# A change to a kernel

A Trainium2 kernel in raw Bass. Each change is traced through the code before it is run; then its result is given, and at the end why.

## The inputs

From the reference program:

~~~python
D_MODEL = 1024
BATCH = 1
SEQ = 256
DEPTH = 1
DEC_BATCH = 8
DEC_SEQ = 1
PAST_LEN = 2048
PAGE_SIZE = 128
N_META = 16
D_POOL = D_MODEL // 2
N_POOL_GROUPS = 4
POOL_GROUP = D_POOL // N_POOL_GROUPS
POOL_WINDOWS = (2, 4, 8, 16)
POOL_BUF = max(POOL_WINDOWS) - 1
D_CONV = D_MODEL // 2
CONV_WIDTH = 3
CONV_BUF = CONV_WIDTH - 1
D_IN_PROJ = D_POOL + 3 * D_CONV + 2 * D_MODEL
N_EXPERTS = 32
TOP_K = 4
D_FF = D_MODEL
SWIGLU_LIMIT = 7.0
SWIGLU_ALPHA = 1.702
MOE_BLOCK = 128
RMS_EPS = 1e-5
kernel_name = 'hybrid_pool_shortconv_moe_step'
_drawn_inputs = setup_inputs
def setup_inputs(seed: int = 0) -> dict:
    key = jax.random.key(seed)
    ks = jax.random.split(key, 24)
    n = jax.random.normal
    f32 = jnp.float32
    return {
        'x_prompt': n(ks[0], (BATCH, SEQ, D_MODEL), f32),
        'x_sample': n(ks[1], (DEC_BATCH, DEC_SEQ, D_MODEL), f32),
        'state_pool': n(ks[2], (DEPTH, DEC_BATCH, POOL_BUF, D_POOL), f32),
        'state_conv': n(ks[3], (DEPTH, DEC_BATCH, CONV_BUF, D_CONV), f32),
        'meta_tokens': n(ks[4], (N_META, D_MODEL), f32),
        'g_mix': 1.0 + 0.01 * n(ks[5], (DEPTH, D_MODEL), f32),
        'w_in': n(ks[6], (DEPTH, D_MODEL, D_IN_PROJ), f32) * D_MODEL ** -0.5,
        'w_pool_grp': n(ks[7], (DEPTH, N_POOL_GROUPS, POOL_GROUP, POOL_GROUP), f32) * POOL_GROUP ** -0.5,
        'pool_scale': 1.0 + 0.02 * n(ks[8], (DEPTH, D_POOL), f32),
        'w_pool_up': n(ks[9], (DEPTH, D_POOL, D_MODEL), f32) * D_POOL ** -0.5,
        'w_conv': n(ks[10], (DEPTH, CONV_WIDTH, D_CONV), f32) * CONV_WIDTH ** -0.5,
        'w_conv_out': n(ks[11], (DEPTH, D_CONV, D_MODEL), f32) * D_CONV ** -0.5,
        'w_o': n(ks[12], (DEPTH, D_MODEL, D_MODEL), f32) * D_MODEL ** -0.5,
        'g_ffn': 1.0 + 0.01 * n(ks[13], (DEPTH, D_MODEL), f32),
        'w_router': n(ks[14], (DEPTH, D_MODEL, N_EXPERTS), f32) * D_MODEL ** -0.5,
        'b_router': 0.01 * n(ks[15], (DEPTH, N_EXPERTS), f32),
        'w_gu': n(ks[16], (DEPTH, N_EXPERTS, D_MODEL, 2 * D_FF), f32) * D_MODEL ** -0.5,
        'b_gu': 0.01 * n(ks[17], (DEPTH, N_EXPERTS, 2 * D_FF), f32),
        'w_down': n(ks[18], (DEPTH, N_EXPERTS, D_FF, D_MODEL), f32) * D_FF ** -0.5,
        'b_down': 0.01 * n(ks[19], (DEPTH, N_EXPERTS, D_MODEL), f32),
        'g_final': 1.0 + 0.01 * n(ks[20], (D_MODEL,), f32),
    }
def setup_inputs(seed=0):
    import zlib
    import numpy as np
    out = dict(_drawn_inputs(seed))
    spreads = {}
    factors = {'b_gu': 8.0, 'b_down': 8.0, 'g_final': 5.868}
    for name, (base, spread) in spreads.items():
        noise = np.random.default_rng([zlib.crc32(name.encode()), seed]).standard_normal(out[name].shape)
        drawn = base * np.exp(spread * noise) if base else spread * noise
        out[name] = __import__('jax').numpy.asarray(drawn.astype(out[name].dtype))
    for name, factor in factors.items():
        out[name] = (out[name] * factor).astype(out[name].dtype)
    return out
~~~

## The kernel

This version passes the check below. Parts that the changes do not touch are left out, as marked.

~~~python
from contextlib import ExitStack
import concourse.bass as bass
from concourse import mybir
ALU = mybir.AluOpType
ACT = mybir.ActivationFunctionType
AXX = mybir.AxisListType.X
F32 = mybir.dt.float32
F32R = mybir.dt.float32r
BF16 = mybir.dt.bfloat16
I32 = mybir.dt.int32
U32 = mybir.dt.uint32
P = 128
D = 1024
KT = D // P
HALF = 512
CH = HALF // P
META, PROMPT, SAMPLE = 16, 256, 8
TOK = PROMPT + SAMPLE
COLS = META + TOK
# ... lines 20 to 23 left out
SLOTS = 64
ROUNDS = -(-TOK // SLOTS)
# ... lines 26 to 31 left out
WIN_SLOTS = 6
LAST_BANKS = (6, 0, 2)
NCHUNK = 32
WARM = (16, 2, 2, 6)
EW = E + 8 - TOPK
# ... lines 37 to 43 stand in the diff
def build(nc, x_prompt, x_sample, state_pool, state_conv, meta_tokens, g_mix, w_in, w_pool_grp, pool_scale,
          w_pool_up, w_conv, w_conv_out, w_o, g_ffn, w_router, b_router, w_gu, b_gu, w_down, b_down, g_final,
          y_prompt, y_sample, new_pool_prompt, new_conv_prompt, new_pool_sample, new_conv_sample):
    with ExitStack() as ctx:
        def sb(name, shape, dt=F32):
            return ctx.enter_context(nc.sbuf_tensor(name, shape, dt))
        def sem(name):
            return ctx.enter_context(nc.semaphore(name))
        with nc.sbuf_tensor("win_low", [P, WIN_SLOTS, 2 * D], F32R) as win_low, \
                nc.sbuf_tensor("win_high", [P, 2, 2 * D], F32R) as win_high, \
                nc.sbuf_tensor("h_high", [P, KT, COLS], F32R) as h_high, \
                nc.sbuf_tensor("values", [P, 10880 - KT * COLS], F32), \
                nc.sbuf_tensor("cb_high", [P, CH, TOK], F32R) as cb_high, \
                nc.sbuf_tensor("pa_low", [P, CH, TOK], F32R) as pa_low, \
                nc.sbuf_tensor("cb_low", [P, CH, TOK], F32R) as cb_low, \
                nc.sbuf_tensor("between", [P, 14336 - 10880 - 3 * CH * TOK], F32), \
                nc.sbuf_tensor("pa_high", [P, CH, TOK], F32R) as pa_high, \
                nc.sbuf_tensor("end_of_ring", [P, 8 * 2 * D - 14336 - CH * TOK], F32), \
                nc.sbuf_tensor("h_low", [P, KT, COLS], F32R) as h_low, \
# ... lines 63 to 71 stand in the diff
        bias_gu = sb("bias_gu", [P, E, 2, CH, 2])
        ident = sb("ident", [P, P])
        slot_no = sb("slot_no", [P, 2 * SLOTS])
        pick = sb("pick", [P, NT, SLOTS], BF16)
        pick_first = sb("pick_first", [P, SLOTS])
        first_scale = sb("first_scale", [P, 1])
        pick_twice = sb("pick_twice", [P, NT, 2 * SLOTS])
        XgT = sb("XgT", [P, KT, SLOTS])
        with nc.sbuf_tensor("junk", [P, 2 * NT * P], BF16) as junk, \
                nc.sbuf_tensor("before_spread", [P, NT * P], F32) as before_spread:
            pass
# ... lines 83 to 86 left out
        actT = sb("actT", [P, CH, 2, SLOTS])
        with nc.sbuf_tensor("rest_high", [P, HALF], F32) as rest_high, \
                nc.sbuf_tensor("rest_low", [P, HALF], F32) as rest_low:
            pass
        y_high = sb("y_high", [P, HALF], F32R)
        y_low = sb("y_low", [P, HALF], F32R)
# ... lines 93 to 97 left out
        PS = ctx.enter_context(nc.psum_tensor("PS", [P, 8, HALF], F32))
        hgu = work[:, 0:1024]
        sig = work[:, 1024:1536]
        act_last = work[:, HALF:2 * HALF].rearrange("p (j h s) -> p j h s", j=CH, h=2)
# ... lines 102 to 105 left out
        scr_a = work[:, 1568:1840]
# ... lines 107 to 115 left out
        gatesT = low[:, 6656:10880].rearrange("p (k t) -> p k t", t=TOK)
# ... lines 117 to 119 left out
        mT = low[:, 14336:16384].rearrange("p (k t) -> p k t", t=PROMPT)
# ... lines 121 to 126 left out
        g_mix_all = low[:, 15360:15360 + D]
# ... lines 128 to 131 left out
        samp_second = sb("samp_second", [SAMPLE, D], BF16)
        XN1 = low[:, 10880:13952].rearrange("p (t n) -> p t n", t=NT)
        samp_stage = work[0:SAMPLE, 0:D]
# ... lines 135 to 156 left out
        sought = route(1, NT * 8).rearrange("p (t e) -> p t e", e=8)
        exs = route(1, NT)
        most = route(1, 1)
# ... lines 160 to 167 stand in the diff
        pool_high = by_rows(win_low[:, 4:6, :])
        conv_out = by_rows(gu_ring[:, 0:2, :])
        conv_low = by_rows(win_low[:, 0:2, :])
# ... lines 171 to 178 left out
        wo_landed = [sem(f"wo_landed{h}") for h in range(2)]
# ... lines 180 to 210 left out
        pa_split = sem("pa_split")
        cb_rounded = sem("cb_rounded")
        cb_split = sem("cb_split")
# ... lines 214 to 219 stand in the diff
        samp_staged = sem("samp_staged")
        resid = sem("resid")
        x2_turned = sem("x2_turned")
# ... lines 223 to 226 left out
        pick_early = sem("pick_early")
        scale_ready = sem("scale_ready")
        logits_done = sem("logits_done")
        shifted = sem("shifted")
        exped = sem("exped")
        mask_ready = sem("mask_ready")
# ... lines 233 to 284 left out
        def _(sp):
            sp.dma_start(Y[:, 0, :], x_prompt[0, 0:P, :]).then_inc(x_landed[0], 16)
            sp.dma_start(g_mix_all, g_mix.to_broadcast([P, D])).then_inc(gmix_landed, 16)
# ... lines 288 to 295 left out
            for b in range(NCHUNK // 2):
                if b >= WIN_SLOTS:
                    sp.wait_ge(z_done, 2 * (b - WIN_SLOTS) + 2)
                sp.dma_start(gu_ring[:, b % WIN_SLOTS, :].rearrange("p (k n) -> p k n", k=KT),
# ... lines 300 to 308 left out
            def load_wo(h):
                sp.dma_start(wo_half[h], w_o[0].rearrange("(k p) n -> p k n", p=P)[:, :, HALF * h:HALF * h + HALF]
                             ).then_inc(wo_landed[h], 16)
            def load_row(e, parity, k):
                m, r = divmod(k, 2)
                sp.dma_start(gu_ring[:, KT * parity + k, :],
                             w_gu[0, e, 2 * P * m:2 * P * m + 2 * P, :].rearrange("(p r) n -> p r n", r=2)[:, r, :]
                             ).then_inc(gu_landed[CH * parity + m], 16)
            def load_gu(e, parity, m):
                src = w_gu[0, bass.ds(e, 1), 2 * P * m:2 * P * m + 2 * P, :].rearrange("a (p r) n -> (a p) (r n)", r=2)
                sp.dma_start(gu_ring[:, KT * parity + 2 * m:KT * parity + 2 * m + 2, :].rearrange("p s n -> p (s n)"),
                             src).then_inc(gu_landed[CH * parity + m], 16)
            def load_down(e, h, dynamic):
                rows = slice(HALF * h, HALF * h + HALF)
                src = w_down[0, bass.ds(e, 1), rows, :].rearrange("a (p j) n -> (a p) (j n)", j=CH) \
                    if dynamic else w_down[0, e, rows, :].rearrange("(p j) n -> p (j n)", j=CH)
# ... lines 325 to 340 stand in the diff
            sp.wait_ge(mixed, 8)
# ... lines 342 to 350 stand in the diff
                    sp.wait_ge(down_used, 4 * i + (2 * h - 2))
                    load_down(e, h, True)
            def item_gu(i, e, parity):
# ... lines 354 to 391 left out
            for q in range(CH):
                h, j = q // 2, 2 * (q % 2)
                sp.dma_start(down_last[:, 2 * q:2 * q + 2, :],
                             w_down[0, E - 1, HALF * h:HALF * h + HALF, :].rearrange("(p j) n -> p j n", j=CH
                                                                                     )[:, j:j + 2, :]
                             ).then_inc(last_landed[q], 16)
            sp.dma_start(g_fin_all, g_final.rearrange("(a n) -> a n", a=1).to_broadcast([P, D])
# ... lines 399 to 406 left out
        def _(pool):
# ... lines 408 to 410 left out
            nc.gpsimd.iota(scr_a.bitcast(I32)[:, 0:2 * SLOTS], pattern=[[0, 2], [1, SLOTS]], base=0,
                           channel_multiplier=0).then_inc(consts, 1)
            pool.wait_ge(consts, 4)
            nc.gpsimd.memset(table[:, :, NT:2 * NT], 0.0).then_inc(consts, 1)
            nc.gpsimd.affine_select(out=ident[:], in_=ident[:], compare_op=ALU.not_equal, fill=1.0, base=0,
                                    pattern=[[-1, P]], channel_multiplier=1).then_inc(consts, 1)
# ... lines 417 to 422 stand in the diff
            act.dma_start(Y[0:SAMPLE, 2, :], x_sample[:, 0, :]).then_inc(x_landed[2], 16)
            act.dma_start(Y[SAMPLE:SAMPLE + META, 2, :], meta_tokens).then_inc(x_landed[2], 16)
# ... lines 425 to 429 left out
            for t in range(NT):
                rows = slice(0, P if t < 2 else SAMPLE + META)
# ... lines 432 to 434 left out
                nc.scalar.activation(stat[rows, 2, t:t + 1], stat[rows, 0, t:t + 1], ACT.Sqrt, scale=1.0 / D,
                                     bias=eps[rows, :]).then_inc(rooted, 1)
            def by_chunk(block, half):
                return block.rearrange("p (k n) -> p k n", k=KT)[:, :, P * half:P * half + P]
            def round_half(half):
                act.wait_ge(win_landed[0], 16)
                nc.scalar.activation(by_chunk(win_high[:, 0, :], half), by_chunk(gu_ring[:, 0, :], half),
                                     ACT.Copy).then_inc(win_rounded, 1)
            def round_block(b):
# ... lines 444 to 446 left out
                nc.scalar.activation(win_high[:, b % 2, :], gu_ring[:, b % WIN_SLOTS, :],
                                     ACT.Copy).then_inc(win_rounded, 1)
            def round_up(half):
                act.wait_ge(up_landed, 16)
                nc.scalar.activation(pool_high[:, 2 * half:2 * half + 2, :], pool_up[:, 2 * half:2 * half + 2, :],
                                     ACT.Copy).then_inc(up_rounded, 1)
            def round_convout(half):
                act.wait_ge(convout_landed, 16)
                nc.scalar.activation(conv_high[:, 2 * half:2 * half + 2, :], conv_out[:, 2 * half:2 * half + 2, :],
                                     ACT.Copy).then_inc(convout_rounded, 1)
            def keep_z(n):
                if n < 12:
                    dst, cols = ((uT, COLS), (cT, COLS), (bT, TOK))[n // 4]
                    act.wait_ge(z_done, n + 1)
                    nc.scalar.activation(dst[:, n % 4, :], PS[:, n % 4, 0:cols], ACT.Copy).then_inc(z_kept, 1)
                elif n >= 16:
                    act.wait_ge(z_done, n + 1)
                    nc.scalar.activation(gatesT[:, n - 16, :], PS[:, n % 4, 0:TOK], ACT.Sigmoid).then_inc(z_kept, 1)
            for n, (high, turned) in enumerate(zip(h_pieces(h_high), turned_pieces())):
# ... lines 466 to 468 left out
                nc.scalar.activation(high, turned, ACT.Copy).then_inc(h_rounded, 1)
# ... lines 470 to 474 left out
            for b in range(NCHUNK // 2):
# ... lines 476 to 481 left out
                if b == 12:
                    round_up(0)
                    act.wait_ge(pa_ready, 4)
                    nc.scalar.activation(pa_high[:], paT, ACT.Copy).then_inc(pa_rounded, 1)
                if b == 13:
                    round_up(1)
                    nc.scalar.activation(cb_high[:], cbT, ACT.Copy).then_inc(cb_rounded, 1)
# ... lines 489 to 496 left out
                if b == 10:
                    act.wait_ge(tails_turned, 2)
                    nc.scalar.activation(tail_u[0:PBUF + SAMPLE, :], PS[0:PBUF + SAMPLE, 5, :],
                                         ACT.Copy).then_inc(tails_kept, 1)
                    nc.scalar.activation(tail_cv[0:CBUF + SAMPLE, :], PS[0:CBUF + SAMPLE, 6, :],
                                         ACT.Copy).then_inc(tails_kept, 1)
# ... lines 503 to 505 left out
                                  ).then_inc(stored, 16)
                    act.dma_start(new_conv_prompt[0, 0], tail_cv[0:CBUF, :]).then_inc(stored, 16)
# ... lines 508 to 513 stand in the diff
                nc.scalar.activation(samp_stage[:, 256 * q:256 * q + 256], PS[32 * q:32 * q + SAMPLE, 4, 0:256],
                                     ACT.Copy).then_inc(samp_staged, 1)
            def root(n, t, squares):
                rows = slice(0, P if t < 2 else SAMPLE)
# ... lines 518 to 520 left out
            def half_squares(n, t, h):
                rows = slice(0, P if t < 2 else SAMPLE)
                if h:
                    act.wait_ge(meaned, 1 + ORDER.index(t))
                nc.scalar.activation(junk[rows, 0:HALF], Y[rows, t, HALF * h:HALF * h + HALF], ACT.Square,
                                     accum_out=stat[rows, 0, t:t + 1]).then_inc(squared, 1)
                if h:
                    act.wait_ge(squared, NT + n + 1)
                    nc.scalar.activation(stat[rows, 2, t:t + 1], stat[rows, 0, t:t + 1], ACT.Sqrt, scale=1.0 / D,
                                         bias=stat[rows, 1, t:t + 1]).then_inc(rooted, 1)
            def part(n, t, h):
                rows = slice(0, P if t < 2 else SAMPLE)
                cols = slice(HALF * h, HALF * h + HALF)
                dst = XP[:, t, cols] if t < 2 else XP[0:SAMPLE, 6, cols]
                nc.scalar.activation(dst, Y[rows, t, cols], ACT.Copy, scale=stat[rows, 3, t:t + 1]
                                     ).then_inc(first_part, 1)
            def next_part(n, t, h):
                rows = slice(0, P if t < 2 else SAMPLE)
                cols = slice(HALF * h, HALF * h + HALF)
                dst = XP[:, 2 + t, cols] if t < 2 else XP[PARTS_AT[1]:PARTS_AT[1] + SAMPLE, 6, cols]
                nc.scalar.activation(dst, rests[(t, h)][rows, :], ACT.Copy).then_inc(second_part, 1)
            def keep_turned(n, t, h):
                act.wait_ge(x2_turned, n + 1)
                if t < 2:
                    nc.scalar.activation(x2T[:, CH * h:CH * h + CH, P * t:P * t + P],
                                         PS[:, TURN_BANKS[t][h], :].rearrange("p (k t) -> p k t", k=CH),
                                         ACT.Copy).then_inc(x2_kept, 1)
                else:
                    nc.scalar.activation(x2T[:, :, 2 * P:TOK],
                                         PS[:, 4, 0:KT * SAMPLE].rearrange("p (k t) -> p k t", k=KT),
                                         ACT.Copy).then_inc(x2_kept, 1)
# ... lines 552 to 575 stand in the diff
                next_part(2 + h, 0, h)
            act.wait_ge(resid, 5)
            half_squares(5, 1, 1)
# ... lines 579 to 586 left out
            def back(i, way=spread, gate=slot_gate, bank=4):
                act.wait_ge(spread_turned, i + 1)
                nc.scalar.activation(way[:].rearrange("p t s -> p (t s)"), PS[:, bank, 0:NT * P],
                                     ACT.Copy).then_inc(spread_ready, 1)
                nc.scalar.activation(gate[:], PS[:, bank, NT * P:NT * P + 1], ACT.Copy).then_inc(spread_ready, 1)
            def high(i, gate=slot_gate, bank=4):
                act.wait_ge(down_used, 4 * i + 4)
                act.wait_ge(spread_ready, 2 * i + 2)
                nc.scalar.activation(y_high[:], PS[:, bank, :], ACT.Copy, scale=gate[:]).then_inc(high_ready, 1)
            def sigmoid(i):
                act.wait_ge(g_ready, i + 1)
                nc.scalar.activation(sig, hgu[:, 0:HALF], ACT.Sigmoid, scale=ALPHA).then_inc(sig_ready, 1)
            def keep_gate(i, first, before=0):
# ... lines 600 to 604 left out
                nc.scalar.activation(hgu[:, 0:HALF], PS[:, 0, :], ACT.Copy).then_inc(gate_kept, 1)
# ... lines 606 to 613 left out
            for t in range(NT):
                cols = P if t < 2 else SAMPLE
                nc.scalar.activation(GT[t][:, 0:cols], PS[0:E, 4, P * t:P * t + cols], ACT.Copy).then_inc(gt_kept, 1)
# ... lines 617 to 633 left out
        def _(pe):
            mm = nc.tensor.matmul
# ... lines 636 to 670 left out
            for n in range(NCHUNK):
# ... lines 672 to 708 left out
                if n == 23:
# ... lines 710 to 712 left out
                    for g in range(CH):
                        mm(PS[:, 4 + g, 0:TOK], grp[:, g, :], pmT[:, g, :], start=True, stop=True
                           ).then_inc(grp_done, 1)
            def branch(n, m, weights, values):
                parts = tuple(zip(weights, values))
                for k in range(CH):
                    for part, (w, x) in enumerate(parts):
                        last = mm(PS[:, 4 + n % 4, 0:TOK], w[:, k, P * m:P * m + P], x[:, k, :],
# ... lines 721 to 726 left out
            for m in range(KT):
                if m >= 4:
                    pe.wait_ge(gated, m - 3)
                branch(m, m, (pool_high, pool_high, pool_low), (pa_high, pa_low, pa_high)).then_inc(pooled, 1)
# ... lines 731 to 734 left out
            for m in range(KT):
                if m < 4:
                    pe.wait_ge(gated, m + 5)
# ... lines 738 to 747 stand in the diff
                m, q = divmod(k, 2)
                return Y[0:rows, t, 2 * P * m:2 * P * m + 2 * P].rearrange("t (p r) -> t r p", r=2)[:, q, :]
            def turn_samples():
# ... lines 751 to 754 left out
            def turn_rows(t, h):
                for k in range(CH):
                    last = nc.tensor.transpose(PS[:, TURN_BANKS[t][h], P * k:P * k + P], by_row(P, t, CH * h + k),
                                               ident[:])
                last.then_inc(x2_turned, 1)
            def route_rows(t, ks=range(KT)):
                rows = P if t < 2 else SAMPLE
                for k in ks:
                    last = mm(PS[0:rows, LOGIT_BANKS[t], E * t:E * t + E], x2T[:, k, P * t:P * t + rows], wr[:, k, :],
                              start=(k == 0), stop=(k == KT - 1))
                if ks[-1] == KT - 1:
                    last.then_inc(logits_done, 1)
            def count(at, lhsT, t, start, stop):
                return mm(PS[:, RANK_BANKS[at] if at < NT else COUNT_BANK, E * at:E * at + E], lhsT, mask_small[:, t, :], start=start, stop=stop)
# ... lines 769 to 819 stand in the diff
            def gather_parts(k, parts, first, final):
                m, q = divmod(k, 2)
                for n, (part, t) in enumerate(parts):
                    last = mm(PS[:, 5, SLOTS * k:SLOTS * k + SLOTS],
# ... lines 824 to 827 left out
            pe.wait_ge(pick_early, 2)
# ... lines 829 to 831 left out
            pe.wait_ge(mask_ready, 3)
# ... lines 833 to 837 left out
            for k in range(KT):
                last = mm(PS[:, 5, SLOTS * k:SLOTS * k + SLOTS], by_row(P, 1, k), pick_first[:], start=False,
# ... lines 840 to 842 left out
            def turn_gates():
                pe.wait_ge(mask_ready, 4)
# ... lines 845 to 847 left out
                last.then_inc(gt_turned, 1)
            def gather():
                for k in range(KT):
# ... lines 851 to 862 stand in the diff
                if t == 0:
                    pe.wait_ge(low_ready, i + 1)
                pe.wait_ge(added, 3 * i + (t + 1))
                scatter(t, bias=bias)
            def gate_up(i, u, landed, two_before, bias=None):
                pe.wait_ge(xg_ready, i + 1)
                for k in range(KT):
                    if k % 2 == 0:
                        pe.wait_ge(gu_landed[CH * u + k // 2], landed)
                    w = gu_ring[:, KT * u + k, :]
                    for b in range(2):
                        for h in range(2):
                            last = mm(PS[SLOTS * h:SLOTS * h + SLOTS, b, :], XgT[:, k, :],
                                      w[:, D * b + HALF * h:D * b + HALF * h + HALF],
                                      start=(k == 0), stop=(k == KT - 1))
                    last.then_inc(gu_used, 1)
                    if two_before is not None and k in (2, 4, 6):
                        scatter_item(two_before, k // 2 - 1, bias == k // 2 - 1)
            def way_back(i, bank=4):
# ... lines 882 to 884 left out
                for t in range(NT):
                    last = mm(PS[:, bank, NT * P:NT * P + 1], pick_twice[:, t, :], cur_back[:, NT + t:NT + t + 1],
                              start=(t == 0), stop=(t == NT - 1))
                last.then_inc(spread_turned, 1)
            def down(i, weights=down_ring, landed=None, bank=4, before=None, acts=actT[:]):
                pe.wait_ge(spread_ready, 2 * i + 2)
                pe.wait_ge(act_ready, i + 1)
                for f in range(KT):
# ... lines 893 to 896 left out
                    for h in range(2):
                        last = mm(PS[SLOTS * h:SLOTS * h + SLOTS, bank, :], acts[:, f % 4, f // 4, :],
# ... lines 899 to 957 left out
        def _(v):
            tt, ts, stt = nc.vector.tensor_tensor, nc.vector.tensor_scalar, nc.vector.scalar_tensor_tensor
# ... lines 960 to 964 left out
            def mark(ins):
                count[0] += 1
                ins.then_inc(dve, 1)
            def done():
                v.wait_ge(dve, count[0])
# ... lines 970 to 984 left out
            def rstd(n, tiles):
                ts(stat[:, 1, tiles], stat[:, 0, tiles], 1.0 / D, EPS, ALU.mult, ALU.add).then_inc(meaned, 1)
# ... lines 987 to 999 left out
            def low_half(half):
                v.wait_ge(win_rounded, half + 1)
                tt(by_chunk(win_low[:, 0, :], half), by_chunk(gu_ring[:, 0, :], half),
                   by_chunk(win_high[:, 0, :], half).bitcast(F32), ALU.subtract).then_inc(win_ready, 1)
            def low_block(b):
                v.wait_ge(win_rounded, b + 2)
                tt(win_low[:, b % WIN_SLOTS, :], gu_ring[:, b % WIN_SLOTS, :],
                   win_high[:, b % 2, :].bitcast(F32), ALU.subtract).then_inc(win_ready, 1)
            for n, (turned, high, rest) in enumerate(zip(turned_pieces(), h_pieces(h_high), h_pieces(h_low))):
                v.wait_ge(h_rounded, n + 1 if n < 4 else 6)
                tt(rest, turned, high.bitcast(F32), ALU.subtract).then_inc(h_ready, 1)
# ... lines 1011 to 1024 left out
            def pooling(g, w):
# ... lines 1026 to 1035 left out
                stt(pmT[:, g, PROMPT:TOK], scr_a[:, 0:SAMPLE], 1.0 / w, uT[:, g, end:COLS], ALU.mult,
                    ALU.subtract).then_inc(pm_ready, 1)
                v.wait_ge(pm_ready, g + 1)
            def gated_value(c):
                v.wait_ge(z_done, 13 + c)
                tt(cvT[:, c, :], PS[:, c, 0:COLS], cT[:, c, :], ALU.mult).then_inc(cv_done, 1)
            def convolution(c):
# ... lines 1043 to 1052 left out
                tt(cbT[:, c, :], scr_a[:, 0:TOK], bT[:, c, :], ALU.mult).then_inc(cb_ready, 1)
                v.wait_ge(cb_ready, c + 1)
            for b in range(NCHUNK // 2):
# ... lines 1056 to 1075 left out
                if b == 13:
                    v.wait_ge(pa_rounded, 1)
                    tt(pa_low[:], paT, pa_high[:].bitcast(F32), ALU.subtract).then_inc(pa_split, 1)
                    up_rest(1)
                    v.wait_ge(cb_rounded, 1)
                    tt(cb_low[:], cbT, cb_high[:].bitcast(F32), ALU.subtract).then_inc(cb_split, 1)
            v.wait_ge(z_kept, 28)
            for m in range(KT):
                v.wait_ge(pooled, m + 1)
                tt(gatesT[:, m, :], PS[:, 4 + m % 4, 0:TOK], gatesT[:, m, :], ALU.mult).then_inc(gated, 1)
                if m in (1, 3):
                    convout_rest(m // 2)
            for m in range(KT):
# ... lines 1089 to 1096 stand in the diff
            mark(nc.vector.tensor_copy(below_small[:], below[:]))
            mark(nc.vector.memset(mask_small[:], 0.0))
            mark(nc.vector.memset(logits, 0.0))
            mark(nc.vector.memset(sought, 0.0))
            mark(nc.vector.memset(pos1, 0.0))
            for r in range(1, ROUNDS):
                mark(nc.vector.memset(bounds[:, r - 1:r], float(SLOTS * r)))
            done()
            mark(nc.vector.memset(logits[:, :, E:EW], MARK))
# ... lines 1106 to 1111 stand in the diff
                    cols = slice(HALF * h, HALF * h + HALF)
                    tt(Y[:, t, cols], PS[:, 2 * t + h, :], Y[:, t, cols], ALU.add).then_inc(resid, 1)
                else:
                    v.wait_ge(samp_staged, 4)
                    tt(Y[0:SAMPLE, 2, :], samp_stage, Y[0:SAMPLE, 2, :], ALU.add).then_inc(resid, 1)
            def half_mean(n, t):
                rows = slice(0, P if t < 2 else SAMPLE)
                v.wait_ge(squared, NT + (1, 3, 4)[n])
                ts(stat[rows, 1, t:t + 1], stat[rows, 0, t:t + 1], 1.0 / D, EPS, ALU.mult, ALU.add).then_inc(meaned, 1)
            def norm(n, t):
                rows = slice(0, P if t < 2 else SAMPLE)
# ... lines 1123 to 1125 left out
            def keep_rest(n, t, h):
                rows = slice(0, P if t < 2 else SAMPLE)
                cols = slice(HALF * h, HALF * h + HALF)
                src = XP[:, t, cols] if t < 2 else XP[0:SAMPLE, 6, cols]
                v.wait_ge(first_part, n + 1)
                stt(rests[(t, h)][rows, :], Y[rows, t, cols], stat[rows, 3, t:t + 1], src, ALU.mult, ALU.subtract
                    ).then_inc(first_rest, 1)
            def keep_third(n, t, h):
                rows = slice(0, P if t < 2 else SAMPLE)
                cols = slice(HALF * h, HALF * h + HALF)
                v.wait_ge(second_part, n + 1)
                v.wait_ge(first_rest, n + 1)
                if t < 2:
                    tt(XP[:, 4 + t, cols], rests[(t, h)], XP[:, 2 + t, cols], ALU.subtract).then_inc(third_part, 1)
                else:
                    step(nc.vector.tensor_copy(samp_second[:, cols], XP[PARTS_AT[1]:PARTS_AT[1] + SAMPLE, 6, cols]))
                    tt(XP[PARTS_AT[2]:PARTS_AT[2] + SAMPLE, 6, cols], rests[(t, h)][rows, :], samp_second[:, cols],
                       ALU.subtract).then_inc(third_part, 1)
            def top_mask(n, t):
                rows = slice(0, P if t < 2 else SAMPLE)
                v.wait_ge(logits_done, n + 1)
                step(stt(logits[rows, t, 0:E], PS[rows, LOGIT_BANKS[t], E * t:E * t + E], stat[rows, 3, t:t + 1], br_all[rows, :],
                         ALU.mult, ALU.add))
# ... lines 1149 to 1151 left out
                tt(mask_small[rows, t, :], others[rows, t, 0:E], logits[rows, t, 0:E], ALU.not_equal
                   ).then_inc(mask_ready, 1)
            def place(t):
                rows = slice(0, P if t < 2 else SAMPLE)
                step(stt(pos1[rows, t, :], PS[rows, RANK_BANKS[t], E * t:E * t + E], 1.0, mask_small[rows, t, :], ALU.add, ALU.mult))
                step(ts(table[rows, 0:E, t], pos1[rows, t, :], -1.0, None, ALU.add))
                if t == 2:
                    for at in PARTS_AT[1:]:
                        mark(nc.vector.tensor_copy(table[at:at + SAMPLE, 0:E, NT - 1], table[0:SAMPLE, 0:E, NT - 1]))
                    done()
            def first_pick(t, n):
                v.wait_ge(ranks, n)
                if t == 2:
                    place(2)
# ... lines 1166 to 1198 stand in the diff
            tt(first_scale[:], mask_small[:, 1, 0:1], stat[:, 3, 1:2], ALU.mult).then_inc(scale_ready, 1)
            v.wait_ge(scale_ready, 1)
            v.wait_ge(ranks, 3)
            stt(pick_first[:], slot_no[:, 0:SLOTS], PS[:, RANK_BANKS[1], E:E + 1],
                first_scale[:].to_broadcast([P, SLOTS]), ALU.is_equal, ALU.mult).then_inc(pick_ready, 1)
            def keep_gathered(count):
                v.wait_ge(gathered, count)
                tt(XgT[:], PS[:, 5, :].rearrange("p (k s) -> p k s", k=KT),
                   g_ffn_cols.unsqueeze(2).to_broadcast([P, KT, SLOTS]), ALU.mult).then_inc(xg_ready, 1)
            tt(ex, logits[:, :, 0:E], sought[:, :, 0:1].to_broadcast([P, NT, E]), ALU.subtract).then_inc(shifted, 1)
            keep_rest(4, 1, 0)
            keep_rest(5, 1, 1)
# ... lines 1211 to 1213 left out
            def fill_slots(r):
                step(ts(table[:, E * r:E * r + E, 0:NT].rearrange("p e t -> p t e"), pos1, -1.0 - SLOTS * r, None,
                        ALU.add))
                for at in PARTS_AT[1:]:
                    mark(nc.vector.tensor_copy(table[at:at + SAMPLE, E * r:E * r + E, NT - 1],
                                               table[0:SAMPLE, E * r:E * r + E, NT - 1]))
                done()
            def make_pick(i):
# ... lines 1222 to 1226 left out
                tt(pick[:], slot_no[:, 0:SLOTS].unsqueeze(1).to_broadcast([P, NT, SLOTS]),
                   cur[:].unsqueeze(2).to_broadcast([P, NT, SLOTS]), ALU.is_equal).then_inc(pick_ready, 1)
            def make_twice(i):
# ... lines 1230 to 1233 left out
                tt(pick_twice[:], slot_no[:].unsqueeze(1).to_broadcast([P, NT, 2 * SLOTS]),
# ... lines 1235 to 1244 left out
            tt(G, ex, exs.unsqueeze(2).to_broadcast([P, NT, E]), ALU.mult).then_inc(mask_ready, 1)
            v.wait_ge(mask_ready, 4)
# ... lines 1247 to 1261 left out
            def add_rows(i, t, bank=6):
                rows = slice(0, P if t < 2 else SAMPLE)
                v.wait_ge(scattered, 3 * i + (t + 1))
                tt(Y[rows, t, :].rearrange("p (h n) -> p h n", h=2), PS[rows, bank:bank + 2, :],
                   Y[rows, t, :].rearrange("p (h n) -> p h n", h=2), ALU.add).then_inc(added, 1)
            gate, up = hgu[:, 0:HALF], hgu[:, HALF:2 * HALF]
            def biased(b, e):
                bias = bias_gu[:, e, b, :, :].rearrange("p j h -> p (j h)") if type(e) is int else \
                    bias_gu[:, bass.ds(e, 1), b, :, :].rearrange("p a j h -> p (a j h)")
                tt(hgu[:, HALF * b:HALF * b + HALF].rearrange("p (c s) -> p c s", s=SLOTS),
                   PS[:, 2 + b, :].rearrange("p (c s) -> p c s", s=SLOTS),
                   bias.unsqueeze(2).to_broadcast([P, 8, SLOTS]), ALU.add).then_inc((g_biased, u_biased)[b], 1)
            def swiglu(i, e, acts=actT[:]):
# ... lines 1275 to 1284 left out
                stt(up, up, 1.0, gate, ALU.add, ALU.mult).then_inc(gu_product, 1)
                v.wait_ge(gu_product, i + 1)
                v.wait_ge(sig_ready, i + 1)
                tt(acts.rearrange("p j h s -> p (j h s)"), up, sig, ALU.mult).then_inc(act_ready, 1)
            def low_part(i, gate=slot_gate, bank=4):
                v.wait_ge(high_ready, i + 1)
                stt(y_low[:], PS[:, bank, :], gate[:], y_high[:].bitcast(F32), ALU.mult,
                    ALU.subtract).then_inc(low_ready, 1)
# ... lines 1293 to 1356 left out
~~~

## The check

Each version is built for the chip and then run in the instruction-level simulator with its race detector on. The run must end, and the outputs must be finite and agree with the reference within bounds. A version can fail by a data race, a semaphore race, a deadlock, NaN or inf, wrong values, a read of memory that it has not written, or a refusal by the build. The simulator fills memory that was never written with NaN and refuses most reads of bytes that still belong to an earlier tile. The race detector takes semaphore waits and drains, with what follows from them, as order. Queue order serves between TensorE's matmuls and transposes, except in the row-tile case below; on another engine it does not order a compute instruction's write after an earlier compute instruction's read, whatever the distance. It also counts as data races, when nothing orders them, two engines on one PSUM bank and 32-partition quadrant, reads included; two matmuls from different row tiles of one tiling mode into one bank and quadrant; and two Pool instructions in which different Q7 cores both read or both write the same 16 partitions, the cores being counted from each operand's start partition. A wait on an engine's compute instruction covers its earlier compute instructions. Most reads of SBUF or PSUM bytes last written under another tensor's name are refused, padding included.

## Change 1, to the kernel above

~~~diff
--- before.py
+++ after.py
@@ -37,7 +37,7 @@
 FILL = (4, 6)
 MARK = -1e38
 GONE = -3e38
-LOGIT_BANKS = (1, 1, 4)
+LOGIT_BANKS = (1, 2, 4)
 RANK_BANKS = (6, 4, 6)
 COUNT_BANK = 7
 TURN_BANKS = ((5, 6), (7, 0))
@@ -63,9 +63,19 @@
                 nc.sbuf_tensor("rest_of_half", [P, CH * D - KT * COLS], F32), \
                 nc.sbuf_tensor("pool_low", [P, CH, D], F32R) as pool_low:
             pass
+        with nc.sbuf_tensor("first_slots", [P, 4, 2 * D], F32), \
+                nc.sbuf_tensor("wo_high_1", [P, KT, HALF], F32R) as wo_high_1, \
+                nc.sbuf_tensor("wo_low_1", [P, KT, HALF], F32R) as wo_low_1, \
+                nc.sbuf_tensor("second_slots", [P, 7, 2 * D], F32), \
+                nc.sbuf_tensor("m_low", [P, KT, PROMPT], F32R) as m_low, \
+                nc.sbuf_tensor("wo_low_0", [P, KT, HALF], F32R) as wo_low_0, \
+                nc.sbuf_tensor("wo_high_0", [P, KT, HALF], F32R) as wo_high_0:
+            pass
         gu_ring = sb("gu_ring", [P, 2 * KT, 2 * D])
         down_ring = sb("down_ring", [P, KT, D])
         Y = sb("Y", [P, NT, D])
+        with nc.sbuf_tensor("m_high", [P, 7, HALF], F32R) as m_high:
+            pass
         XP = sb("XP", [P, 7, D], BF16)
         work = sb("work", [P, 2112])
         table = sb("table", [P, ITEMS + 2, 2 * NT])
@@ -160,8 +170,11 @@
         over = route(1, ROUNDS - 1)
         bounds = route(1, ROUNDS - 1)
         g_ffn_cols = params[:, 24:32]
-        wo_half = [down_ring[:, CH * h:CH * h + CH, :].rearrange("p a b -> p (a b)").rearrange("p (k n) -> p k n", k=KT)
-                   for h in range(2)]
+        wo_half = [down_ring[:, 0:CH, :].rearrange("p a b -> p (a b)").rearrange("p (k n) -> p k n", k=KT),
+                   gu_ring[:, 6:8, :].rearrange("p a b -> p (a b)").rearrange("p (k n) -> p k n", k=KT)]
+        wo_high, wo_low = (wo_high_0, wo_high_1), (wo_low_0, wo_low_1)
+        def m_high_of(k):
+            return m_high[:, 2 * (k // 4):2 * (k // 4) + 2, P * (k % 4):P * (k % 4) + P]
         def by_rows(slots):
             return slots.rearrange("p s n -> p (s n)").rearrange("p (k n) -> p k n", k=CH)
         pool_up = down_ring[:, CH:2 * CH, :]
@@ -214,6 +227,12 @@
         convout_rounded = sem("convout_rounded")
         convout_split = sem("convout_split")
         pooled = sem("pooled")
+        summed = sem("summed")
+        m_rounded = sem("m_rounded")
+        m_split = sem("m_split")
+        wo_rounded = sem("wo_rounded")
+        wo_split = sem("wo_split")
+        wo_high_read = sem("wo_high_read")
         gated = sem("gated")
         mixed = sem("mixed")
         wo_done = sem("wo_done")
@@ -325,16 +344,11 @@
                 sp.dma_start(down_ring[:, CH * h:CH * h + CH, :].rearrange("p j n -> p (j n)"), src
                              ).then_inc(down_landed[h], 16)
             load_wo(0)
-            for k in (6, 7):
-                load_row(0, 0, k)
+            load_wo(1)
             load_row(1, 1, 0)
             sp.wait_ge(cb_ready, 4)
             for k in (1, 2):
                 load_row(1, 1, k)
-            sp.wait_ge(pooled, 8)
-            load_wo(1)
-            for k in (4, 5):
-                load_row(0, 0, k)
             sp.wait_ge(branches, 8)
             for k in range(CH):
                 load_row(0, 0, k)
@@ -342,9 +356,14 @@
             for k in (3, 4, 5, 6):
                 load_row(1, 1, k)
             sp.wait_ge(wo_done, 3)
-            load_down(0, 0, False)
+            for h in range(2):
+                load_down(0, h, False)
+            sp.wait_ge(wo_high_read, 1)
+            for k in (4, 5):
+                load_row(0, 0, k)
             sp.wait_ge(wo_done, 5)
-            load_down(0, 1, False)
+            for k in (6, 7):
+                load_row(0, 0, k)
             load_row(1, 1, 7)
             def item_down(i, e):
                 for h in range(2):
@@ -417,6 +436,11 @@
             nc.gpsimd.affine_select(out=below[:], in_=below[:], compare_op=ALU.is_gt, fill=0.0, base=0,
                                     pattern=[[1, P]], channel_multiplier=-1).then_inc(consts, 1)
             nc.gpsimd.tensor_copy(slot_no[:], scr_a.bitcast(I32)[:, 0:2 * SLOTS]).then_inc(consts, 1)
+            for k in range(KT):
+                pool.wait_ge(m_rounded, k + 1)
+                nc.gpsimd.tensor_tensor(out=m_low[:, k, :].rearrange("p (t n) -> p t n", t=2),
+                                        in0=mT[:, k, :].rearrange("p (t n) -> p t n", t=2),
+                                        in1=m_high_of(k).bitcast(F32), op=ALU.subtract).then_inc(m_split, 1)
         @block.scalar
         def _(act):
             act.dma_start(Y[:, 1, :], x_prompt[0, P:2 * P, :]).then_inc(x_landed[1], 16)
@@ -508,6 +532,25 @@
                     act.dma_start(new_conv_sample[0, :, CBUF - 1, :], tail_cv[CBUF:CBUF + SAMPLE, :]
                                   ).then_inc(stored, 16)
             nc.scalar.preload_act_table(ACT.Sqrt)
+            def round_wo(h, j):
+                act.wait_ge(wo_landed[h], 16)
+                nc.scalar.activation(wo_high[h][:, 4 * j:4 * j + 4, :], wo_half[h][:, 4 * j:4 * j + 4, :],
+                                     ACT.Copy).then_inc(wo_rounded, 1)
+            def round_m(k):
+                act.wait_ge(summed, k + 1)
+                nc.scalar.activation(m_high_of(k), mT[:, k, :].rearrange("p (t n) -> p t n", t=2),
+                                     ACT.Copy).then_inc(m_rounded, 1)
+            act.wait_ge(pooled, 8)
+            round_wo(0, 0)
+            round_wo(0, 1)
+            round_m(0)
+            round_m(1)
+            round_wo(1, 0)
+            round_m(2)
+            round_m(3)
+            round_wo(1, 1)
+            for k in range(4, KT):
+                round_m(k)
             act.wait_ge(stored, 16 * 6)
             act.wait_ge(wo_done, 1)
             for q in range(4):
@@ -552,24 +595,24 @@
             act.wait_ge(resid, 1)
             for h in range(2):
                 half_squares(h, 2, h)
+            keep_turned(0, 2, None)
+            act.wait_ge(resid, 2)
+            half_squares(2, 0, 0)
+            act.wait_ge(resid, 3)
+            half_squares(3, 1, 0)
             act.wait_ge(normed, 4)
             for h in range(2):
                 part(h, 2, h)
+            keep_turned(1, 0, 0)
+            keep_turned(2, 1, 0)
             for h in range(2):
                 act.wait_ge(first_rest, h + 1)
                 next_part(h, 2, h)
-            keep_turned(0, 2, None)
-            act.wait_ge(resid, 2)
-            half_squares(2, 0, 0)
-            keep_turned(1, 0, 0)
-            act.wait_ge(resid, 3)
-            half_squares(3, 1, 0)
-            keep_turned(2, 1, 0)
             act.wait_ge(resid, 4)
             half_squares(4, 0, 1)
+            keep_turned(3, 0, 1)
             act.wait_ge(normed, 5)
             part(2, 0, 0)
-            keep_turned(3, 0, 1)
             part(3, 0, 1)
             for h in range(2):
                 act.wait_ge(first_rest, 3 + h)
@@ -738,10 +781,20 @@
                 else:
                     pe.wait_ge(mixed, m - 3)
                 branch(m, m, (conv_high, conv_high, conv_low), (cb_high, cb_low, cb_high)).then_inc(branches, 1)
-            def out_project(t, h, ks=range(KT)):
+            def out_highs(t, h, ks=range(KT)):
                 for k in ks:
-                    last = mm(PS[:, 2 * t + h, :], mT[:, k, P * t:P * t + P],
-                              wo_half[h][:, k, :], start=(k == 0), stop=(k == KT - 1))
+                    pe.wait_ge(wo_rounded, 2 * h + k // 4 + 1)
+                    pe.wait_ge(m_rounded, k + 1)
+                    mm(PS[:, 2 * t + h, :], m_high_of(k)[:, t, :], wo_high[h][:, k, :], start=(k == 0), stop=False)
+                    pe.wait_ge(m_split, k + 1)
+                    last = mm(PS[:, 2 * t + h, :], m_low[:, k, P * t:P * t + P], wo_high[h][:, k, :],
+                              start=False, stop=False)
+                return last
+            def out_lows(t, h, ks=range(KT)):
+                for k in ks:
+                    pe.wait_ge(wo_split, 2 * h + k // 4 + 1)
+                    last = mm(PS[:, 2 * t + h, :], m_high_of(k)[:, t, :], wo_low[h][:, k, :], start=False,
+                              stop=(k == KT - 1))
                 if ks[-1] == KT - 1:
                     last.then_inc(wo_done, 1)
             def by_row(rows, t, k):
@@ -769,51 +822,53 @@
             def fill(n):
                 for _ in range(n):
                     mm(PS[:, 3, :], ones[:], XP[:, 0, 0:HALF], start=True, stop=True)
-            pe.wait_ge(wo_landed[0], 16)
             pe.wait_ge(z_kept, 28)
-            for k in range(KT - 1):
-                pe.wait_ge(mixed, k + 1)
-                out_project(0, 0, range(k, k + 1))
+            out_highs(0, 0)
             pe.wait_ge(mixed, 8)
-            pe.wait_ge(wo_landed[1], 16)
+            for h in range(2):
+                pe.wait_ge(wo_landed[h], 16)
             for k in range(KT):
                 for q in range(4):
                     last = mm(PS[32 * q:32 * q + SAMPLE, 4, 0:256], mT_samp[:, k, :],
                               wo_half[q // 2][:, k, 256 * (q % 2):256 * (q % 2) + 256], start=(k == 0),
                               stop=(k == KT - 1))
             last.then_inc(wo_done, 1)
-            out_project(0, 0, range(KT - 1, KT))
+            out_highs(1, 0)
+            out_highs(0, 1)
             pe.wait_ge(resid, 1)
             turn_samples()
-            out_project(1, 0)
-            pe.wait_ge(resid, 2)
-            turn_rows(0, 0)
+            out_lows(0, 0)
+            out_lows(1, 0)
             pe.wait_ge(wr_ready, 1)
             pe.wait_ge(x2_kept, 1)
             route_rows(2)
-            out_project(0, 1)
+            out_lows(0, 1)
+            out_highs(1, 1, range(0, 2))
+            pe.wait_ge(resid, 2)
+            turn_rows(0, 0)
+            out_highs(1, 1, range(2, 4))
             pe.wait_ge(resid, 3)
             turn_rows(1, 0)
-            out_project(1, 1, range(0, 2))
+            out_highs(1, 1, range(4, 6))
             pe.wait_ge(resid, 4)
             turn_rows(0, 1)
             pe.wait_ge(x2_kept, 2)
             route_rows(0, range(0, 4))
-            out_project(1, 1, range(2, 3))
+            out_highs(1, 1, range(6, 8)).then_inc(wo_high_read, 1)
+            out_lows(1, 1, range(0, 4))
             pe.wait_ge(x2_kept, 4)
-            route_rows(0, range(4, 8))
             pe.wait_ge(mask_ready, 1)
             count(2, below_small[:], 2, True, True).then_inc(ranks, 1)
-            out_project(1, 1, range(3, 6))
+            route_rows(0, range(4, 8))
+            out_lows(1, 1, range(4, 8))
+            route_rows(1, range(0, 4))
+            pe.wait_ge(resid, 5)
+            turn_rows(1, 1)
             pe.wait_ge(mask_ready, 2)
             count(0, ones[:], 2, True, False)
             count(0, below_small[:], 0, False, True).then_inc(ranks, 1)
             count(1, ones[:], 2, True, False)
             count(1, ones[:], 0, False, False)
-            out_project(1, 1, range(6, 8))
-            route_rows(1, range(0, 4))
-            pe.wait_ge(resid, 5)
-            turn_rows(1, 1)
             fill(FILL[0])
             pe.wait_ge(x2_last_kept, 1)
             route_rows(1, range(4, 8))
@@ -851,12 +906,14 @@
                     last = gather_parts(k, ((0, 0), (2, 0), (4, 0), (1, 1), (3, 1), (5, 1), (6, 2)), True, True)
                 last.then_inc(gathered, 1)
             def scatter(t, way=spread, bank=6, bias=False):
-                for h in range(2):
-                    rows = slice(SLOTS * h, SLOTS * h + SLOTS)
-                    if bias:
+                halves = [(h, slice(SLOTS * h, SLOTS * h + SLOTS)) for h in range(2)]
+                if bias:
+                    for h, _ in halves:
                         mm(PS[:, bank + h, :], GT[t], bdown_rows[t][:, HALF * h:HALF * h + HALF],
                            start=True, stop=False)
+                for h, rows in halves:
                     mm(PS[:, bank + h, :], way[rows, t, :], y_high[rows, :], start=not bias, stop=False)
+                for h, rows in halves:
                     last = mm(PS[:, bank + h, :], way[rows, t, :], y_low[rows, :], start=False, stop=True)
                 last.then_inc(scattered, 1)
             def scatter_item(i, t, bias=False):
@@ -1089,8 +1146,7 @@
                 v.wait_ge(branches, m + 1)
                 v.wait_ge(gated, m + 1)
                 step(tt(scr_a[:, 0:TOK], PS[:, 4 + m % 4, 0:TOK], gatesT[:, KT + m, :], ALU.mult))
-                mark(tt(mT[:, m, :], gatesT[:, m, 0:PROMPT], scr_a[:, 0:PROMPT], ALU.add))
-                done()
+                tt(mT[:, m, :], gatesT[:, m, 0:PROMPT], scr_a[:, 0:PROMPT], ALU.add).then_inc(summed, 1)
                 tt(mT_samp[:, m, :], gatesT[:, m, PROMPT:TOK], scr_a[:, PROMPT:TOK], ALU.add).then_inc(mixed, 1)
                 v.wait_ge(mixed, m + 1)
             mark(nc.vector.memset(ones[:], 1.0))
@@ -1106,6 +1162,12 @@
             v.wait_ge(late_landed, 80)
             tt(wr[:], wr[:], g_ffn_cols.unsqueeze(2).to_broadcast([P, KT, E]), ALU.mult).then_inc(wr_ready, 1)
             done()
+            def wo_rest(h, j):
+                v.wait_ge(wo_done, 1)
+                v.wait_ge(wo_rounded, 2 * h + j + 1)
+                ks = slice(4 * j, 4 * j + 4)
+                tt(wo_low[h][:, ks, :], wo_half[h][:, ks, :], wo_high[h][:, ks, :].bitcast(F32), ALU.subtract
+                   ).then_inc(wo_split, 1)
             def residual(t, h):
                 if t < 2:
                     v.wait_ge(wo_done, 2 * h + t + 2)
@@ -1166,33 +1228,37 @@
                     return tt(pick[:, 2, :], slot_no[:, 0:SLOTS], table[:, 0, 2:3].to_broadcast([P, SLOTS]), ALU.is_equal)
                 return stt(pick[:, t, :], slot_no[:, 0:SLOTS], PS[:, RANK_BANKS[t], E * t:E * t + 1],
                            mask_small[:, t, 0:1].to_broadcast([P, SLOTS]), ALU.is_equal, ALU.mult)
+            wo_rest(0, 0)
+            wo_rest(0, 1)
             residual(2, None)
             half_mean(0, 2)
+            wo_rest(1, 0)
+            wo_rest(1, 1)
             norm(0, 2)
-            for h in range(2):
-                keep_rest(h, 2, h)
-            for h in range(2):
-                keep_third(h, 2, h)
             residual(0, 0)
             half_mean(1, 0)
             residual(1, 0)
             half_mean(2, 1)
             top_mask(0, 2)
             residual(0, 1)
+            for h in range(2):
+                keep_rest(h, 2, h)
             norm(1, 0)
+            v.wait_ge(mask_ready, 1)
+            first_pick(2, 1).then_inc(pick_early, 1)
             keep_rest(2, 0, 0)
             keep_rest(3, 0, 1)
-            v.wait_ge(mask_ready, 1)
-            first_pick(2, 1).then_inc(pick_early, 1)
             top_mask(1, 0)
+            residual(1, 1)
             for h in range(2):
-                keep_third(2 + h, 0, h)
-            v.wait_ge(mask_ready, 2)
-            first_pick(0, 2).then_inc(pick_early, 1)
-            residual(1, 1)
+                keep_third(h, 2, h)
             v.wait_ge(x2_turned, 5)
             nc.vector.tensor_copy(x2T[:, CH:KT, P:2 * P], PS[:, TURN_BANKS[1][1], :].rearrange("p (k t) -> p k t", k=CH)
                                   ).then_inc(x2_last_kept, 1)
+            v.wait_ge(mask_ready, 2)
+            first_pick(0, 2).then_inc(pick_early, 1)
+            for h in range(2):
+                keep_third(2 + h, 0, h)
             norm(2, 1)
             top_mask(2, 1)
             v.wait_ge(mask_ready, 3)
~~~

### Trace

1. The hunks in order.
- `LOGIT_BANKS`: logits of tile 1 move from PSUM bank 1 to bank 2.
- New alias block: `wo_high_1`, `wo_low_1`, `m_low`, `wo_low_0`, `wo_high_0` (F32R) over `gu_ring` and `down_ring`; `m_high` over `XP`.
- `wo_half[1]` moves to `gu_ring[:, 6:8]`; `m_high_of(k)` is a [P, 2, 128] view of `m_high`.
- Six new semaphores.
- SP: `load_wo(1)` moves early; `sp.wait_ge(pooled, 8)` goes; rows 4 to 7 of expert 0 and `load_down(0, 1)` move.
- Pool: eight `tensor_tensor` write `m_low`.
- ACT: `round_wo`, `round_m` added; `keep_turned`, `part`, `half_squares` reordered.
- PE: `out_project` becomes `out_highs` and `out_lows`; sequence reordered; `scatter` reordered.
- DVE: `summed` replaces `mark`/`done`; `wo_rest` added; sequence reordered.

2. Alias addresses, in slots of 2·D floats. `first_slots` covers 0 to 3, `wo_high_1` (KT·HALF = 4096 floats) 4 and 5, `wo_low_1` 6 and 7, `second_slots` 8 to 14, `m_low` (2048 floats) 15. That totals the 16 slots of `gu_ring`. Then `wo_low_0` lies on `down_ring[:, 0:4]` and `wo_high_0` on `down_ring[:, 4:8]`. Each low part is therefore written in place over its `wo_half`. `m_high` is 7·512·4 = 14336 bytes, the size of `XP` (7·1024·2). The alias blocks are freed at once and add no space.

3. `wo_high_0` overwrites `pool_up = down_ring[:, CH:2 * CH, :]`. Are its readers finished? `act.wait_ge(pooled, 8)` precedes `round_wo(0, 0)`, and the pooled matmuls read `pool_high` and `pool_low`, both derived from `pool_up`. `pool_high` is `win_low[:, 4:6]`, in slots 4 and 5 if `win_low` starts at the ring's base; `wo_high_1` overwrites it after the same wait. Closed by `pooled` 8.

4. Early `load_wo(1)` writes ring slots 6 and 7 at the place where `load_row(0, 0, k)` for k in (6, 7) wrote the same slots, so the preceding SP wait still guards it. That wait is left out.

5. In-place `wo_rest`. The sample matmuls read raw `wo_half`; `v.wait_ge(wo_done, 1)` orders the overwrite after them, and `wo_rounded` orders it after ACT's read. Counts: `wo_rounded` 1, 2 for h = 0 and 3, 4 for h = 1, matching `2 * h + j + 1` and `2 * h + k // 4 + 1`. After the overwrite PE reads only `wo_low`, behind `wo_split`.

6. `m_high` and `m_low`. `round_m(k)` waits `summed` k+1; Pool waits `m_rounded` k+1, which carries `summed`; PE waits both. `m_high_of(k)` uses rows 0, 1 for k < 4 and rows 2, 3 otherwise, which are `XP` rows 0 to 3. Where `mT` lies relative to slot 15 depends on `low`, whose definition is left out. Pool operands are all SBUF and start at partition 0, so each core keeps its own 16 partitions.

7. `XP` writes against PE reads of `m_high`. `part(h, 2, h)`, `next_part(h, 2, h)` and `keep_third(h, 2, h)` touch row 6 only. `part(2, 0, 0)` writes `XP[:, 0, 0:512]` in bf16, bytes 0 to 1023 of row 0, that is `m_high[:, 0, 0:256]`: tile 0, k = 0 and 1. Its last reader is `out_lows(0, 1)`, which raises `wo_done` to 4. ACT passes `act.wait_ge(resid, 4)`, and `residual(0, 1)` waits `wo_done` 2+0+2 = 4. Row 1 belongs to tile 1 and is written after `resid` 5, hence `wo_done` 5.

8. Row 2. `next_part(2 + h, 0, h)` writes `XP[:, 2 + 0, cols]`, which is `m_high[:, 2]`: tile 0, k = 4 to 7. Its last reader is again `out_lows(0, 1)`; tile 1 uses row 3. Closed by `resid` 4. `keep_third(2 + h, 0, h)` writes row 4, unused by `m_high_of`.

9. `fill` reads `XP[:, 0, 0:HALF]`, last written as `m_high` until `part(2, 0, 0)` runs. Is that write ordered before `fill(FILL[0])`? PE waits `mask_ready` 2, raised by `top_mask(1, 0)`, which follows `keep_rest(2, 0, 0)` on DVE with `v.wait_ge(first_part, 3)`. That count is `part(2, 0, 0)`. `fill` writes bank 3 after `pe.wait_ge(resid, 5)`, so the residual read of bank 3 is over.

10. `wo_done` order: samples 1, `out_lows(0, 0)` 2, `(1, 0)` 3, `(0, 1)` 4, `(1, 1)` 5, equal to `2 * h + t + 2`. SP: `wo_done` 3 frees `wo_low_0`; `wo_high_0` was last read in `out_highs(1, 0)`, earlier on PE. `wo_high_read` follows the last `out_highs(1, 1)`; DVE's reads of `wo_high_1` precede `wo_split` 4, which `out_lows(0, 1)` awaited. `wo_done` 5 frees slots 6, 7 and 15.

11. PSUM groups. Banks 0, 2, 1 open with `start=True` in `out_highs` and stay open. Between, the sample matmuls and `route_rows(2)` use bank 4. Bank 0 is reused by `turn_rows(1, 1)` after `resid` 5. Bank 1 takes `route_rows(0)` after `resid` 4. Bank 2 takes `route_rows(1)` after `resid` 3. The Trainium skill, "PSUM — Partial Sum Buffer", states that a first matmul clears bits only in its own bank, so no open group is cut.

12. Bank conflicts. `route_rows(1, range(0, 4))` now may overlap `top_mask(1, 0)` reading bank 1; the move to bank 2 separates them. It needs `x2_kept` 3, covered by `pe.wait_ge(x2_kept, 4)`. Bank 4: the sample write waits `mixed` 8; `turn_samples` follows `resid` 1 and so `samp_staged` 4; `route_rows(2)` follows `x2_kept` 1; `count(1, ...)` follows `mask_ready` 2. Bank 6: `count(2)` follows `x2_kept` 4, ACT's read; `first_pick(2, 1)` precedes `top_mask(1, 0)`, so `count(0)` is ordered. `first_pick(0, 2)` reads bank 6, while DVE's copy reads bank 0. Bank 7 was read under `x2_kept` 3.

13. Cycles. DVE `wo_rest(0, ·)` needs `wo_done` 1, which needs only `mixed` 8 and `out_highs(0, 0)`. `residual(2)` needs ACT staging. `norm(0, 2)` needs ACT's first squares. `residual(0, 0)` needs `out_lows(0, 0)`, behind `resid` 1. ACT's `resid` 2 and 3 waits are met before DVE needs `part`. `keep_turned(1)` and `(2)` need `turn_rows` behind `resid` 2, 3 and `out_lows(0, 1)`. `keep_rest(h, 2, h)` needs `part`, already issued. `top_mask(1, 0)` needs `x2_kept` 4, which needs `resid` 4 and `first_rest` 2, both earlier on DVE. No cycle appears.

14. Same-engine neighbours. On ACT, `junk` is written by successive Squares. `half_squares(2, 0, 0)` follows `half_squares(1, 2, 1)` with its `squared` wait. Before `half_squares(3, 1, 0)` stands `resid` 3, behind `half_mean(1, 0)`, which waits `squared` NT+3. Before `half_squares(4, 0, 1)` stands `resid` 4, behind `half_mean(2, 1)`. On DVE, the removed `done()` is replaced by `v.wait_ge(mixed, m + 1)`, which covers the earlier `mT` write.

15. `scatter`. The halves use row tiles at partitions 0 and 64 and write banks `bank` and `bank + 1`; each bank keeps its order bias, high, low. The bias matmul and a later half matmul share a bank; their tile sizes depend on shapes left out.

16. Legality. `m_low` is F32R written from Pool; whether the builder accepts that, the Trainium skill does not say. F32R matmul operands are produced under their own names before being read.

17. Weighing. No printed line yields a fault. The riskiest new access is the rewriting of `m_high` bytes as `XP` while `out_lows(1, 1)` still runs, closed by `act.wait_ge(resid, 4)` for rows 0 and 2. Residual risk lies in the Pool F32R write and the reordered `scatter`. A pass is forecast.

Verdict before the run: it passes the check (chance of passing: 66 in 100).

### Result

The version passed the check. It also gave the right result on a Trainium2 chip.

## Why change 1 passed

A near version failed with a data race:

~~~text
PsumBankConflict: PSUM bank conflict (core 0): DVE READ(PS) and the earlier PE WRITE(PS) both use PSUM bank 1, partitions 0-31, and nothing orders them: the earlier instruction is PE instruction #1218 and engine DVE is only synchronized with PE instructions through #1210.
Prior Instruction I-2402 :  PE Matmult out=[dt.float32@PS_set+544:[[4096, 128], [1, 32]]] in=[dt.float32@wr_set+96:[[256, 128], [1, 32]], dt.float32@work_set+920:[[2112, 128], [1, 128]]] start_tensor_calc=False stop_tensor_calc=False tile_size=(128, 128) tile_position=(0, 0) 
[cut]
~~~

From that version to this one:

~~~diff
--- before.py
+++ after.py
@@ -38,5 +38,5 @@
 MARK = -1e38
 GONE = -3e38
-LOGIT_BANKS = (1, 1, 4)
+LOGIT_BANKS = (1, 2, 4)
 RANK_BANKS = (6, 4, 6)
 COUNT_BANK = 7
~~~

The tightest place is the reordered routing. PE now issues `route_rows(0, range(4, 8))`, `out_lows(1, 1, range(4, 8))` and `route_rows(1, range(0, 4))`, and only afterwards `pe.wait_ge(mask_ready, 2)`. In the earlier passing kernel that wait stood before `route_rows(1, range(0, 4))`, so `top_mask(1, 0)` had finished reading bank 1 before tile 1's logits went there. Now DVE's read is ordered only by `v.wait_ge(logits_done, n + 1)`, which covers tile 0's matmuls and nothing later.

The near version kept `LOGIT_BANKS = (1, 1, 4)`. I-2402 writes at `PS_set+544` = 512 + 32: bank 1, columns `E * t` for t = 1. It reads `wr_set+96` = 3 × 32, so k = 3, the last matmul of `route_rows(1, range(0, 4))`. The DVE reader is not named, but the counts fit `top_mask(1, 0)`, reading columns 0 to 31: #1210 stands eight PE instructions before #1218, matching the four matmuls of `out_lows(1, 1, range(4, 8))` and the four of `route_rows(1, range(0, 4))`, which places it at the matmul that raises `logits_done` to 2. The columns are disjoint, but the Trainium skill, "PSUM — Partial Sum Buffer", states that two engines on one bank and quadrant collide whatever the address. The message agrees.

`LOGIT_BANKS = (1, 2, 4)` sends tile 1 to bank 2. Its earlier reader, `residual(1, 0)`, is covered by `pe.wait_ge(resid, 3)`; its next, `top_mask(2, 1)`, waits for `logits_done` 3.

The trace in hindsight. Step 12 decided it: it named `route_rows(1, range(0, 4))` against `top_mask(1, 0)` on bank 1 and the move to bank 2. Step 17 ranked the `m_high`/`XP` reuse above it, although the near run fails on the bank.

Step 13 is true but short in "needs `resid` 4 and `first_rest` 2": the path also runs through `x2_turned` 4 and `logits_done` 2. Its "needs only `mixed` 8 and `out_highs(0, 0)`" is false: the sample matmuls also wait for both `wo_landed` semaphores. Step 10 misses a reader in "`wo_high_0` was last read in `out_highs(1, 0)`": DVE's `wo_rest(0, 0)` and `wo_rest(0, 1)` read it too and may run later; `wo_split` 2, which `out_lows(0, 0)` awaits before `wo_done` reaches 3, covers them.

Steps 4, 6 and 15 rested on left-out lines (the SP wait before the early loads, `low`, scatter shapes). The build and the chip run settle the F32R write from Pool and the reordered `scatter`.

To carry over. When a PE sequence is reordered so that a matmul moves ahead of a semaphore wait, list every VectorE or ScalarE read of the same PSUM bank and quadrant that this wait covered; disjoint columns do not separate them, another bank or a wait does.
